# A change to a kernel

A Trainium2 kernel in raw Bass. Each change is traced through the code before it is run; then its result is given, and at the end why.

## The inputs

From the reference program:

~~~python
D_MODEL = 1024
BATCH = 1
SEQ = 256
DEPTH = 1
PLE_DIM = 256
EPS = 1e-6
LRU_WIDTH = 1024
LRU_BLOCKS = 8
LRU_BLOCK = LRU_WIDTH // LRU_BLOCKS
LRU_CONV = 4
LRU_C = 8.0
N_HEADS = 8
HEAD_DIM = 128
N_KV_HEADS = 2
GROUP = N_HEADS // N_KV_HEADS
ATTN_WIDTH = N_HEADS * HEAD_DIM
KV_WIDTH = N_KV_HEADS * HEAD_DIM
IDX_HEADS = 8
IDX_DIM = 64
TOPK_MAX = 256
Q_BLOCK = 128
N_BUCKETS = 32
MAX_DISTANCE = 128
D_FF = 3072
FFN_CONV = 3
IN_SPLITS = (LRU_WIDTH, LRU_WIDTH, ATTN_WIDTH, KV_WIDTH, KV_WIDTH,
             IDX_HEADS * IDX_DIM, IDX_DIM, IDX_HEADS, D_MODEL, D_MODEL)
IN_WIDTH = sum(IN_SPLITS)
CHUNK = 64
LEFT_CHUNKS = 8
BAND = (LEFT_CHUNKS + 1) * CHUNK
NEG = -1e30
A_HEADS = 8
A_HEAD_DIM = 64
A_WIDTH = A_HEADS * A_HEAD_DIM
REL_CLIP = 128
B_HEADS = 4
B_HEAD_DIM = 64
B_V_DIM = 2 * B_HEAD_DIM
B_QK_WIDTH = B_HEADS * 2 * B_HEAD_DIM
B_WIDTH = B_HEADS * B_V_DIM
T5_BUCKETS = 32
T5_MAX_DIST = 128
N_BRANCH = 2
D_FF_2 = 2816
_drawn_inputs = setup_inputs
def setup_inputs(seed=0):
    out = dict(first_inputs(seed))
    for name, value in second_inputs(seed + 1).items():
        if name != "x":
            out[name + "_2"] = value
    return out
def setup_inputs(seed=0):
    import zlib
    import numpy as np
    out = dict(_drawn_inputs(seed))
    spreads = {}
    factors = {'lru_conv_b': 3.221,
     'lru_ba': 64.0,
     'lru_bx': 40.198,
     'q_norm': 7.33,
     'k_norm': 8.0,
     'ffn_conv_b': 8.0,
     'ple_norm': 6.156,
     'ffn1_norm_2': 3.158,
     'b_gate_2': 8.0,
     'rel_bias_a_2': 22.392,
     'lambda_q2_2': 45.432,
     'lambda_k2_2': 200.0,
     'subln_g_2': 3.654,
     'ffn2_norm_2': 3.857,
     'lambda_k1_2': 2.898}
    for name, (base, spread) in spreads.items():
        noise = np.random.default_rng([zlib.crc32(name.encode()), seed]).standard_normal(out[name].shape)
        drawn = base * np.exp(spread * noise) if base else spread * noise
        out[name] = __import__('jax').numpy.asarray(drawn.astype(out[name].dtype))
    for name, factor in factors.items():
        out[name] = (out[name] * factor).astype(out[name].dtype)
    return out
~~~

## The kernel

This version passes the check below. Parts that the changes do not touch are left out, as marked.

~~~python
import math
from contextlib import ExitStack
import numpy as np
import concourse.bass as bass
from concourse import mybir
F32 = mybir.dt.float32
F32R = mybir.dt.float32r
ACT = mybir.ActivationFunctionType
ALU = mybir.AluOpType
AX = mybir.AxisListType.X
P = 128
T = 256
D = 1024
K = D // P
# ... lines 15 to 19 left out
H1, H2 = F1 // P, F2 // P
# ... lines 21 to 33 left out
U, FIRST_GROUP, LAST_READER, UNIT_NAME = {}, [], [], []
for _name, _n in UNIT_COUNTS:
    U[_name] = len(FIRST_GROUP)
# ... lines 37 to 46 left out
READ_BY = {e: [0] for e in "AD"}
# ... lines 48 to 67 left out
HI, _at = {}, 0
for _name, _n in [("N0", K), ("MRG1", 4), ("N1", K), ("N2", K), ("N3", K), ("N4", K), ("MRG2", 4), ("N5", K)]:
    HI[_name] = _at
# ... lines 71 to 90 left out
for _e, _work in {6: dict(S=(6, 7)), 7: dict(S=(8,), T=(6,)), 8: dict(S=(9,), T=(7,), O=(6,)),
                  9: dict(S=(10,), T=(8,), O=(7,)), 10: dict(S=(11,), T=(9,), O=(8,)), 11: dict(T=(10,), O=(9,)),
                  12: dict(S=(12, 13), T=(11,), O=(10,)), 13: dict(S=(14,), O=(11,)), 14: dict(S=(15,), T=(12,)),
                  15: dict(S=(16,), O=(12,)), 16: dict(S=(17,), T=(13,)), 17: dict(O=(13,)),
                  18: dict(T=(14,)), 19: dict(O=(14,))}.items():
# ... lines 96 to 102 stand in the diff
    f = np.float32
    rel = np.arange(REL) - 255
    dist = np.maximum(-rel, 0)
    large = 16 + (np.log(np.maximum(dist, 1).astype(f) / f(16)) / f(math.log(8)) * f(16)).astype(np.int32)
# ... lines 107 to 109 left out
    both = np.where(rel > 0, 16, 0) + np.where(n < 8, n, np.minimum(large, 15))
    buckets = np.arange(32)[:, None]
    return np.concatenate([buckets == causal[None], buckets == both[None]], axis=1).astype(f)
def build(nc, A, onehots, out):
    with ExitStack() as ctx:
        def sb(name, shape, dt=F32):
            return ctx.enter_context(nc.sbuf_tensor(name, shape, dt))
        def sem(name):
            return ctx.enter_context(nc.semaphore(name))
# ... lines 119 to 122 left out
        xh = sb("xh", [P, K, T], F32R)
        xl = sb("xl", [P, K, T], F32R)
        hh = sb("hh", [P, H1, T], F32R)
        hl = sb("hl", [P, H1, T], F32R)
        page_x = sb("page_x", [P, K, T])
        page_g = sb("page_g", [P, K, T])
        page_y = sb("page_y", [P, K, T])
        page_q = sb("page_q", [P, K, T])
# ... lines 131 to 137 left out
        root = sb("root", [P, 512])
# ... lines 139 to 155 left out
        banks = [ctx.enter_context(nc.psum_tensor(f"bank{i}", [P, 512], F32)) for i in range(8)]
        lin = banks[0:3]
        down = banks[3:5]
        score_bank = banks[3:5]
        turn_bank, o_bank, stat_bank = banks[5], banks[6], banks[7]
# ... lines 161 to 168 left out
        lgate, prod = page_g, page_g
# ... lines 170 to 188 left out
        def param(name, r=0):
            c = COLUMN[name] + r
            return prm[:, c:c + 1] if isinstance(c, int) else prm[:, bass.ds(c, 1)]
        x_loaded = [sem("x_loaded0"), sem("x_loaded1")]
        gain_loaded, gain_turned, gain_ready = sem("gain_loaded"), sem("gain_turned"), sem("gain_ready")
        p_loaded, prm_loaded, misc_loaded = sem("p_loaded"), sem("prm_loaded"), sem("misc_loaded")
        loaded = [sem(f"loaded{i}") for i in range(RING)]
        rounded = sem("rounded")
        rest = sem("rest")
        mm_done = sem("mm_done")
        read_a, read_d = sem("read_a"), sem("read_d")
        lo_done = sem("lo_done")
        late_lows = sem("late_lows")
        hi_done = sem("hi_done")
        consts = sem("consts")
        x_turned, x_copied = sem("x_turned"), sem("x_copied")
        prm_turned, prm_ready = sem("prm_turned"), sem("prm_ready")
        p_turned, p_ready = sem("p_turned"), sem("p_ready")
        tab_mm, tab_sb, tab_out, clip_loaded, clip_ready = sem("tab_mm"), sem("tab_sb"), sem("tab_out"), sem("clip_loaded"), sem("clip_ready")
        bias_in = [sem(f"bias_in{i}") for i in range(3)]
        bias_masked = sem("bias_masked")
        sq_done, stat_done, root_done, diag_done, inv_done = (
            sem("sq_done"), sem("stat_done"), sem("root_done"), sem("diag_done"), sem("inv_done"))
        xn_done, xh_done = sem("xn_done"), sem("xh_done")
        hsq, hstat, hroot, hdiag, hinv, hnorm = sem("hsq"), sem("hstat"), sem("hroot"), sem("hdiag"), sem("hinv"), sem("hnorm")
        s_done, relu_done, logit_done, exp_done, prob_done = sem("s_done"), sem("relu_done"), sem("logit_done"), sem("exp_done"), sem("prob_done")
        score_acc, masked, topk_done, mask_done = sem("score_acc"), sem("masked"), sem("topk_done"), sem("mask_done")
        tr_done, pt_done, o_done, oh_done, ol_done, ob_ready = (
            sem("tr_done"), sem("pt_done"), sem("o_done"), sem("oh_done"), sem("ol_done"), sem("ob_ready"))
        dve_seq, act_seq, pool_seq = sem("dve_seq"), sem("act_seq"), sem("pool_seq")
        tap_done, gelu_done, lru_y, yh_done = sem("tap_done"), sem("gelu_done"), sem("lru_y"), sem("yh_done")
        wi_turned, wi_ready, ki_twice = sem("wi_turned"), sem("wi_ready"), sem("ki_twice")
        ob_copied = sem("ob_copied")
        lru_exp, lru_sq, lru_m2, lru_mult, lru_h, lru_ix = (
# ... lines 223 to 228 stand in the diff
        ple_mul = sem("ple_mul")
        lam_ready = sem("lam_ready")
        fin_turned, fin_copied, stored = sem("fin_turned"), sem("fin_copied"), sem("stored")
        block = ctx.enter_context(nc.Block())
        def group(u):
            return FIRST_GROUP[u]
        @block.sync
        def _(sp):
# ... lines 237 to 242 left out
            def load(u, pieces, i3=0):
                if u >= RING:
                    sp.wait_ge(rest, u - RING + 1 + 3 * i3)
                for dst, src in pieces(raw[:, u % RING, :]):
                    sp.dma_start(dst, src).then_inc(loaded[u % RING], LOADED // PIECES[0])
# ... lines 248 to 253 left out
            def small_loads():
                for t, rows in enumerate(PARAM_ROWS[1:], 1):
                    r = 0
                    for name, n in rows:
# ... lines 258 to 260 left out
                        src = a.rearrange("l (r p) -> (l r) p", p=P) if len(a.shape) == 2 else a.rearrange("(r p) -> r p", p=P)
                        sp.dma_start(prow[r:r + n, t, :], src).then_inc(prm_loaded, 16)
# ... lines 263 to 317 left out
            def load_down(name, w, parts):
                wv = A[w][0].rearrange("(k p) n -> p k n", p=P)
                with sp.Fori(0, K) as c:
                    k0 = 0
# ... lines 322 to 356 left out
        def o_view(t, bank=None):
# ... lines 358 to 367 left out
            src = (o_bank if t < 12 or bank is not None else ob_raw(t))[part, 0:nh * P].rearrange("p (n t) -> p n t", n=nh)
            return part, tiles, slice(i * P, i * P + P), src
        @block.scalar
        def _(act):
            def round_unit(u, i3=0):
                act.wait_ge(loaded[u % RING], LOADED * (u // RING + 1) + LOADED * i3)
                if u >= RING:
                    act.wait_ge(mm_done, group(u - RING + 1) + 3 * i3)
                w = width(u)
                act.activation(wh[:, u % RING, 0:w], raw[:, u % RING, 0:w], ACT.Copy).then_inc(rounded, 1)
            def group_done(g, i3=0):
                act.wait_ge(mm_done, g + 1 + 3 * i3)
            def evac(g, dst, src=None, func=ACT.Copy, **kw):
                group_done(g)
                act.activation(dst, lin[g % 3][:, :] if src is None else src, func, **kw).then_inc(read_a, 1)
            def square_x(event, value, k0, nk):
                act.wait_ge(event, value)
                act.activation(squares[:, k0:k0 + nk, :], x[:, k0:k0 + nk, :], ACT.Square).then_inc(sq_done, 1)
            def preload(func):
                act.activation(scrap[:, :], ones[:, 0:1], func)
            def rms_root(n):
                act.wait_ge(stat_done, n + 1)
                for i in range(2):
# ... lines 391 to 396 stand in the diff
            act.dma_start(prow[0:8, 0, :], A["mix_norm"].rearrange("l (r p) -> (l r) p", p=P)).then_inc(gain_loaded, 16)
            act.wait_ge(consts, CONSTS)
            preload(ACT.Sqrt)
            for e in range(4):
                square_x(x_copied, e + 1, 2 * e, 2)
            act.wait_ge(gain_turned, 1)
            act.activation(prm[:, 0:8], score_bank[1][:, 0:8], ACT.Copy).then_inc(gain_ready, 1)
            round_unit(0)
# ... lines 405 to 411 left out
            act.activation(prm[:, c:PARAM_START[4]], score_bank[0][:, c:PARAM_START[4]], ACT.Copy, scale=0.5).then_inc(prm_ready, 1)
            group_done(0)
            act.activation(kidx[0:72, :], lin[0][0:72, 0:T], ACT.Copy).then_inc(read_a, 1)
            act.wait_ge(tab_mm, 1)
            act.activation(table[:, :], turn_bank[0:8, 0:REL], ACT.Copy).then_inc(tab_sb, 1)
# ... lines 417 to 419 left out
            act.activation(pT[:, :, :], score_bank[1][:, :], ACT.Copy).then_inc(p_ready, 1)
            act.wait_ge(wi_turned, 1)
            act.activation(wi_s[:, :], stat_bank[:, 0:16], ACT.Copy, scale=8 ** -0.5).then_inc(wi_ready, 1)
# ... lines 423 to 428 left out
            act.activation(table[0:4, :], o_bank[0:4, 0:REL], ACT.Copy).then_inc(tab_sb, 1)
# ... lines 430 to 466 left out
            def o_high(t):
                part, tiles, tok, src = o_view(t)
# ... lines 469 to 473 left out
            def first_tap(m):
                g = group(U[f"LX{m}"])
                group_done(g)
                for s in range(2):
                    n = 2 * m + s
                    act.activation(conv[:, n, :], lin[g % 3][:, s * T:(s + 1) * T], ACT.Identity, bias=param("lru_conv_b", n),
                                   scale=param("lru_conv_w", 24 + n)).then_inc(tap_done, 1)
# ... lines 481 to 535 left out
            def lru_tanhs(b, blocks):
                if b == 1 and 0 in blocks:
                    act.wait_ge(lo_done, LO["Y0"] + 2)
                for n in blocks:
# ... lines 540 to 542 left out
                    act.activation(li[:, n, :], lin[g % 3][:, T:2 * T], ACT.Tanh, bias=param("lru_bx", 4 * b + n),
                                   scale=0.5).then_inc(read_a, 1)
# ... lines 545 to 571 left out
            for m in range(4):
# ... lines 573 to 585 left out
                elif m == 1:
                    act.wait_ge(read_a, READ_BY["A"][group(U["LG3"]) + 1])
# ... lines 588 to 595 left out
            for m in range(4):
# ... lines 597 to 600 left out
                evac(group(U["GB"] + m), gate_b[:, 2 * m:2 * m + 2, :], func=ACT.Tanh, scale=0.5)
# ... lines 602 to 604 left out
            y_high(1)
            for u in range(U["YB"], U["WO"]):
                round_unit(u + 2)
            def merged_high(n, page):
# ... lines 609 to 647 stand in the diff
                    one(r, 0, r < n_hidden - 1)
            def ffn_down(name, n):
                preload(ACT.Sqrt)
                def square(c, i2, xc, slot):
                    act.wait_ge(read_d, READ_BY["D"][group(U[name]) + 3 * c + 3] + i2)
                    act.activation(squares[:, slot:slot + 1, :], xc, ACT.Square).then_inc(sq_done, 1)
                for r in range(3):
                    round_unit(U[name] + r + 2)
                square(0, 0, x[:, 0:1, :], 0)
                with act.Fori(0, 3) as c2:
                    for s in range(2):
                        for r in range(3):
                            round_unit(U[name] + 3 * s + r + 5, c2 * 2)
                        act.wait_ge(added, ADDED[n] + s - 1 + c2 * 2)
                        square(s + 1, c2 * 2, x[:, bass.ds(c2 * 2 + s + 1, 1), :], 1 + s)
                for u in range(U[name] + 23, U[name] + 26):
# ... lines 664 to 670 stand in the diff
                evac(group(U["PR"]) + m, page_g[:, 2 * m:2 * m + 2, :])
            norm_high(2)
            for m in range(2, 4):
                evac(group(U["PR"]) + m, page_g[:, 2 * m:2 * m + 2, :])
            round_unit(U["PR"] + 2)
            for m in range(4):
                round_unit(U["PG"] + m + 2)
# ... lines 678 to 689 stand in the diff
            va_in, vb_in = (v.rearrange("p (i d) -> p i d", i=2) for v in (va, vb))
            for e in range(20):
                u = U["QA"] + e
                round_unit(u + 2)
                g = group(u)
                m = e % 2
                bank = lin[g % 3]
# ... lines 697 to 700 left out
                elif e < 10:
                    if e == 6:
                        act.wait_ge(lo_done, LO["N4"] + POOL_LOWS)
                    evac(g, page_y[:, 2 * (e - 6):2 * (e - 6) + 2, :])
                else:
# ... lines 706 to 708 left out
                    act.activation(page[:, r + 1, :], bank[:, T:2 * T], ACT.Tanh, bias=param("b_gate_2", 2 * (e - 12) + 1),
                                   scale=0.5).then_inc(read_a, 1)
# ... lines 711 to 715 left out
                for t in MIX2[e].get("O", ()):
                    if t >= 12:
# ... lines 718 to 721 left out
                        act.activation(ob_raw(t), o_bank[:, 0:w], ACT.Copy).then_inc(ob_copied, 1)
                for a in MIX2[e].get("S", ()):
                    exps(a)
            round_unit(U["BA"] + 2)
            head_root(5, stat_bank, 8)
            for u in range(U["BA"] + 1, U["WO2"]):
                if u == U["BA"] + 2:
                    for t in (12, 13, 14):
# ... lines 730 to 739 stand in the diff
            for f in range(4):
                act.wait_ge(fin_turned, f + 1)
                h, i = f // 2, f % 2
                act.activation(xtok[:, i, h * 512:(h + 1) * 512], fin_banks[f][:, :], ACT.Copy, scale=rms[:, i:i + 1]).then_inc(fin_copied, 1)
        @block.gpsimd
        def _(pool):
# ... lines 746 to 752 left out
            def split_norm(n, name):
                for k in range(POOL_LOWS):
                    pool.wait_ge(xh_done, HI[name] + k + 1)
                    pool.tensor_tensor(xl[:, k, :], squares[:, k, :], xh[:, k, :].bitcast(F32), ALU.subtract).then_inc(lo_done, 1)
# ... lines 757 to 768 left out
            def split(high, low, src):
                pool.tensor_copy(high, src).then_inc(hi_done, 1)
                seq[0] += 1
                pool.wait_ge(hi_done, seq[0])
                pool.tensor_tensor(low, src, high.bitcast(F32), ALU.subtract).then_inc(lo_done, 1)
# ... lines 774 to 787 left out
            def split_hidden(name, n_hidden):
                base = seq[0]
                def one(r, i):
                    j = r + 3 * i if isinstance(i, int) else None
                    pool.wait_ge(read_d, READ_BY["D"][group(U[name]) + r + 1] + 3 * i)
                    if j is None:
                        high, low = hh[:, bass.ds(i * 3 + r, 1), :], hl[:, bass.ds(i * 3 + r, 1), :]
                    else:
                        high, low = hh[:, j:j + 1, :], hl[:, j:j + 1, :]
                    src = prod[:, r % 3:r % 3 + 1, :]
                    pool.tensor_copy(high, src).then_inc(hi_done, 1)
                    pool.wait_ge(hi_done, base + r + 1 + 3 * i)
                    pool.tensor_tensor(low, src, high.bitcast(F32), ALU.subtract).then_inc(lo_done, 1)
# ... lines 801 to 825 left out
            pool.wait_ge(mm_done, group(U["PR"]) - 2)
# ... lines 827 to 839 left out
        def _(dve):
# ... lines 841 to 847 left out
            def rest_unit(u, i3=0):
                dve.wait_ge(rounded, u + 1 + 3 * i3)
                w = width(u)
                s = u % RING
                dve.tensor_tensor(wl[:, s, 0:w], raw[:, s, 0:w], wh[:, s, 0:w].bitcast(F32), ALU.subtract).then_inc(rest, 1)
            def rest_half(u, s, signal):
# ... lines 854 to 872 stand in the diff
            rest_unit(0)
            dve.wait_ge(gain_ready, 1)
            normalize(0)
            rest_unit(1)
            dve.wait_ge(misc_loaded, 16 * 7)
            for v in range(2):
                n = mark(dve.tensor_tensor(lamp[:, v, :], lamv[:, 2 * v, :], lamv[:, 2 * v + 1, :], ALU.mult))
# ... lines 880 to 882 left out
            dve.tensor_copy(clip_table[:, 0:127], clip_table[:, 127:128].to_broadcast([8, 127])).then_inc(clip_ready, 1)
# ... lines 884 to 889 left out
            def add_scores(n):
# ... lines 891 to 893 left out
                for m, h in enumerate(heads):
                    src, s = logit[:, n % 2, m * w:(m + 1) * w], score[:, i, 0:w]
# ... lines 896 to 914 left out
            def find_top(i, rounds):
                w = P * (i + 1)
                for r in rounds:
                    src = score[:, i, 0:w] if r == 0 else work[:, 0:w]
# ... lines 919 to 983 left out
            def probs(a):
# ... lines 985 to 992 left out
                else:
                    need(mark(dve.tensor_scalar(r, r, lam[:, 5:6], None, ALU.mult)))
                    dve.wait_ge(prob_done, a)
                    first = logit[:, (a - 1) % 4, :].rearrange("p (n k) -> p n k", n=nh)
# ... lines 997 to 1000 left out
            def o_low(t):
                part, tiles, tok, src = o_view(t)
# ... lines 1003 to 1005 left out
            def conv4(m):
# ... lines 1007 to 1009 left out
                for j in (2, 1, 0):
                    for s in range(2):
                        n, lag = 2 * m + s, 3 - j
# ... lines 1013 to 1084 left out
            def gated(name, m, page):
                g = group(U[name]) + m
                dve.wait_ge(mm_done, g + 1)
                part = page[:, 2 * m:2 * m + 2, :].rearrange("p a t -> p (a t)")
                dve.scalar_tensor_tensor(out=part, in0=part, scalar=1.0, in1=lin[g % 3][:, :], op0=ALU.add,
                                         op1=ALU.mult).then_inc(read_d, 1)
            def merge(n, m, page, name):
                dve.wait_ge(read_d, READ_BY["D"][group(U[name]) + m + 1])
                dve.tensor_tensor(page[:, 2 * m:2 * m + 2, :], page[:, 2 * m:2 * m + 2, :], page_x[:, 2 * m:2 * m + 2, :],
                                  ALU.add).then_inc(merged_done, 1)
            for m in range(4):
                rest_unit(U["YB"] + m + 2)
                gated("YB", m, page_x)
            for m in range(4):
# ... lines 1099 to 1105 stand in the diff
                    bank = lin[group(u) % 3]
                    if m < 3:
                        part = x[:, 2 * m:2 * m + 2, :].rearrange("p a t -> p (a t)")
# ... lines 1109 to 1144 stand in the diff
                    one(r, 0, r < n_hidden - 1)
            def ffn_down(name, scale):
                g = group(U[name])
                def add(c, bank, xc):
                    dve.scalar_tensor_tensor(out=xc, in0=bank, scalar=scale, in1=xc, op0=ALU.mult, op1=ALU.add).then_inc(read_d, 1)
                with dve.Fori(0, 3) as c2:
                    for s in range(2):
                        for r in range(3):
                            rest_unit(U[name] + 3 * s + r + 2, c2 * 2)
                        dve.wait_ge(mm_done, g + 3 * s + 3 + 6 * c2)
                        add(s, down[s][:, 0:T], x[:, bass.ds(c2 * 2 + s, 1), :].rearrange("p a t -> p (a t)"))
                for c in (6, 7):
                    for u in range(U[name] + 3 * c + 2, U[name] + 3 * c + (5 if c == 6 else 4)):
                        if u < N_UNITS:
                            rest_unit(u)
                    dve.wait_ge(mm_done, g + 3 * c + 3)
# ... lines 1161 to 1167 stand in the diff
            rest_unit(U["PR"] + 2)
            for m in range(4):
                part, pr = page_x[:, 2 * m:2 * m + 2, :], page_g[:, 2 * m:2 * m + 2, :]
                dve.wait_ge(read_a, READ_BY["A"][group(U["PG"] + m) + 1])
                for n, (a, b) in enumerate(((0, 2),) if m < 3 else ((0, 1), (1, 2))):
                    at = 2 * (m + n)
                    dve.tensor_tensor(part[:, a:b], part[:, a:b], pr[:, a:b], ALU.mult).then_inc(ple_mul, 1)
                    dve.wait_ge(ple_mul, at + 1)
                    xp = x[:, 2 * m + a:2 * m + b, :]
# ... lines 1177 to 1187 stand in the diff
            dve.wait_ge(bias_masked, 2)
            dve.wait_ge(act_seq, 4)
            for e in range(20):
                rest_unit(U["QA"] + e + 2)
# ... lines 1192 to 1200 left out
            dve.wait_ge(read_a, READ_BY["A"][group(U["BA"])])
            for e in range(4):
                if e:
                    rest_unit(U["BA"] + e + 2)
                if e == 1:
                    head_norm(5, page_q[:, 0:2, :].rearrange("p a t -> p (a t)"), gsub[:, :], stat_bank)
                    head_norm(6, page_q[:, 2:4, :].rearrange("p a t -> p (a t)"), gsub[:, :], turn_bank)
                    for t in (12, 13, 14):
                        o_low(t)
                name, page = (("BA", page_g), ("BB", page_x))[e // 2]
                for m in (2 * (e % 2), 2 * (e % 2) + 1):
# ... lines 1212 to 1221 stand in the diff
                dve.tensor_scalar(page_g[:, k, :], x[:, k, :], param("final_norm_2", k), None, ALU.mult).then_inc(xn_done, 1)
            dve.wait_ge(root_done, 7)
            dve.reciprocal(rms[:, :], rms[:, :]).then_inc(inv_done, 1)
        @block.tensor
        def _(pe):
            mm = pe.matmul
            def three(ps, slot, w0, high, low, first, last):
                w = wh[:, slot, w0:w0 + P]
                mm(ps, w, high, start=first, stop=False)
                mm(ps, w, low, start=False, stop=False)
                return mm(ps, wl[:, slot, w0:w0 + P], high, start=False, stop=last)
            def bank_free(g):
                if g >= 3 and LAST_READER[g - 3] != "-":
                    e = LAST_READER[g - 3]
# ... lines 1236 to 1248 stand in the diff
                if per == 1 and k >= POOL_LOWS:
                    pe.wait_ge(late_lows, (K - POOL_LOWS) * NORM_INDEX[name] + k - POOL_LOWS + 1)
                elif k % per == 0:
                    pe.wait_ge(lo_done, LO[name] + k // per + 1)
            def first_pairs(u, name, per=1):
                unit_ready(u)
                if name in EARLY:
                    pe.wait_ge(early_half, EARLY[name])
                else:
                    unit_ready(u + 1)
                for v in (u, u + 1):
                    bank_free(group(v))
                for k in range(K):
                    if k % per == 0:
                        pe.wait_ge(xh_done, HI[name] + k // per + 1)
                    for v in (u, u + 1):
                        for j, w in ((0, wh), (1, wl)):
                            mm(lin[group(v) % 3][:, 0:T], w[:, v % RING, k * 256:k * 256 + P], xh[:, k, :],
                               start=(k == 0 and j == 0), stop=False)
                half_pair(u, 0, (1,), lambda k: low_ready(name, k, per))
                half_pair(u, 1).then_inc(mm_done, 1)
                unit_ready(u + 1)
                half_pair(u + 1, 0, (1,))
                half_pair(u + 1, 1).then_inc(mm_done, 1)
            def pair(u, i3=0, free=True):
                unit_ready(u, i3)
                g = group(u)
                if free:
                    bank_free(g)
                half_pair(u, 0)
                half_pair(u, 1).then_inc(mm_done, 1)
            def tokens(u):
# ... lines 1281 to 1292 left out
                ins.then_inc(mm_done, 1)
            def sum_tile(square, first, last):
                for i in range(2):
                    ins = mm(sum_banks[i][:, 0:1], square[:, i * P:(i + 1) * P], ones[:, 0:1], start=first, stop=last)
                return ins
            def sum_squares(event, k0, nk):
                pe.wait_ge(sq_done, event)
                for k in range(k0, k0 + nk):
# ... lines 1301 to 1311 stand in the diff
                sum_tile(squares[:, 7, :], False, True).then_inc(stat_done, 1)
            def sum_added_down(n, part):
                if part == 0:
                    pe.wait_ge(added, ADDED[n] + 6)
# ... lines 1316 to 1319 left out
            def spread_inv(n):
                pe.wait_ge(diag_done, n + 1)
                mm(stat_bank[:, 0:T], ones[:, 0:P], root[:, 0:T], start=True, stop=True).then_inc(inv_done, 1)
# ... lines 1323 to 1328 left out
            def head_spread(n, diagonals, bank=stat_bank):
# ... lines 1330 to 1332 left out
                mm(bank[:, :], ones[:, 0:P], diagonals, start=True, stop=True).then_inc(hinv, 1)
# ... lines 1334 to 1336 left out
            def keep_clock(n, u):
                for _ in range(n):
                    mm(turn_bank[:, 0:T], wh[:, u % RING, 0:P], wh[:, u % RING, 0:T], start=True, stop=True)
# ... lines 1340 to 1479 left out
            def lru_gates(b):
                u = U[f"RI{b}"]
                unit_ready(u)
                for n in range(4):
# ... lines 1484 to 1489 left out
                    ins.then_inc(mm_done, 1)
# ... lines 1491 to 1503 left out
            def hidden_pair(u, t0, lows=None):
# ... lines 1505 to 1511 left out
                ins.then_inc(mm_done, 1)
# ... lines 1513 to 1517 left out
                hidden_pair(U["YA"] + m, 8)
            def out_product(name, parts, n):
                for m in range(4):
                    if m == 0:
# ... lines 1522 to 1537 stand in the diff
                        pair(u0 + 3 + r, i, free=False)
                for u in range(u0 + n_hidden // 3 * 3, u0 + n_hidden):
                    pair(u)
            def ffn_down(name, parts, lows, n):
                u0, g0 = U[name], group(U[name])
                def one(c, i6=0):
                    k0 = 0
                    for r, nk in enumerate(parts):
                        u = u0 + 3 * c + r
                        unit_ready(u, i6)
                        if c == 0:
                            pe.wait_ge(lo_done, lows + k0 + nk)
                        for k in range(nk):
                            ins = three(down[c % 2][:, 0:T], u % RING, k * P, hh[:, k0 + k, :], hl[:, k0 + k, :],
                                        k0 + k == 0, k0 + k == sum(parts) - 1)
                        ins.then_inc(mm_done, 1)
                        k0 += nk
                one(0)
                one(1)
                with pe.Fori(0, 2) as i:
                    for r in range(2):
                        pe.wait_ge(read_d, READ_BY["D"][g0 + 3 * r + 3] + 2 * i)
                        one(2 + r, 2 * i)
                for c in (6, 7):
                    pe.wait_ge(read_d, READ_BY["D"][g0 + 3 * (c - 2) + 3])
# ... lines 1563 to 1570 left out
            for m in range(4):
# ... lines 1572 to 1577 left out
                ins.then_inc(mm_done, 1)
                if m == 0:
                    sum_added_down(2, 1)
                if m == 1:
                    spread_inv(2)
            pe.wait_ge(early_half, EARLY["N2"])
            bank_free(group(U["PG"]))
            half_pair(U["PG"], 0, (0, 2), lambda k: pe.wait_ge(xh_done, HI["N2"] + k + 1))
            half_pair(U["PG"], 0, (1,), lambda k: low_ready("N2", k))
            unit_ready(U["PG"])
# ... lines 1588 to 1594 stand in the diff
                u = U["QA"] + e
                if e in (4, 5, 10, 11):
                    tokens(u)
                elif e == 0:
                    unit_ready(u)
                    keep_clock(10, u)
                    spread_inv(4)
# ... lines 1602 to 1605 left out
                if e == 6:
                    pe.wait_ge(read_a, READ_BY["A"][group(U["VA"] + 2)])
                if e == 12:
                    pe.wait_ge(read_a, READ_BY["A"][group(U["VB"] + 2)])
# ... lines 1610 to 1615 left out
            def branch(u, t0, between=None):
                unit_ready(u)
                for m in range(2):
# ... lines 1619 to 1626 left out
                    ins.then_inc(mm_done, 1)
# ... lines 1628 to 1670 left out
~~~

## The check

Each version is built for the chip and then run in the instruction-level simulator with its race detector on. The run must end, and the outputs must be finite and agree with the reference within bounds. A version can fail by a data race, a semaphore race, a deadlock, NaN or inf, wrong values, a read of memory that it has not written, or a refusal by the build. The simulator fills memory that was never written with NaN and refuses most reads of bytes that still belong to an earlier tile.

## Change 1, to the kernel above

~~~diff
--- before.py
+++ after.py
@@ -96,7 +96,8 @@
     MIX2[_e] = _work
 CONSTS = 4
 HI_POOL = 0
-EARLY = {f"N{n}": n for n in range(1, 6)}
+EARLY = {"N2": 1, "N4": 2}
+UNSCALED = {1: (0, 16), 3: (1, 14), 5: (2, 14)}
 NORM_INDEX = {f"N{n}": n for n in range(6)}
 NORMS = ["mix_norm", "ffn_norm", "ple_norm", "ffn1_norm_2", "mix_norm_2", "ffn2_norm_2", "final_norm_2"]
 def bucket_one_hots():
@@ -223,6 +224,9 @@
             sem("lru_exp"), sem("lru_sq"), sem("lru_m2"), sem("lru_mult"), sem("lru_h"), sem("lru_ix"))
         merged_done = sem("merged_done")
         early_half = sem("early_half")
+        ux_high, ux_low = sem("ux_high"), sem("ux_low")
+        inv_copied = sem("inv_copied")
+        scaled = sem("scaled")
         added = sem("added")
         last_add = sem("last_add")
         last_tap, taps, act_done = sem("last_tap"), sem("taps"), sem("act_done")
@@ -391,6 +395,9 @@
                     ins = act.activation(rms[:, i:i + 1], sum_banks[i][:, 0:1], ACT.Sqrt, bias=eps[:, :], scale=1.0 / D)
                 ins.then_inc(root_done, 1)
             def norm_high(n):
+                if n in UNSCALED:
+                    act.wait_ge(inv_done, n + 1)
+                    act.activation(root[:, T:2 * T], stat_bank[:, 0:T], ACT.Copy).then_inc(inv_copied, 1)
                 for k in range(K):
                     act.wait_ge(xn_done, K * n + k + 1)
                     act.activation(xh[:, k, :], squares[:, k, :], ACT.Copy).then_inc(xh_done, 1)
@@ -609,39 +616,54 @@
                 for m in range(4):
                     act.wait_ge(merged_done, 4 * n + m + 1)
                     act.activation(xh[:, 2 * m:2 * m + 2, :], page[:, 2 * m:2 * m + 2, :], ACT.Copy).then_inc(xh_done, 1)
-            def out_squares(name):
+            def unscaled_high(n, k0, nk):
+                for k in range(k0, k0 + nk):
+                    act.activation(hh[:, UNSCALED[n][1] + k, :], x[:, k, :], ACT.Copy, scale=param(NORMS[n], k)).then_inc(ux_high, 1)
+            def last_tiles(n, event6, value6, event7, value7):
+                act.wait_ge(event6, value6)
+                unscaled_high(n, 6, 1)
+                act.wait_ge(event7, value7)
+                unscaled_high(n, 7, 1)
+                square_x(event6, value6, 6, 1)
+                square_x(event7, value7, 7, 1)
+            def out_squares(name, n):
                 preload(ACT.Sqrt)
                 for m in range(4):
                     round_unit(U[name] + m + 2)
                     if m < 3:
                         square_x(read_d, READ_BY["D"][group(U[name] + m) + 1], 2 * m, 2)
-                square_x(last_add, 1 if name == "WO" else 2, 6, 1)
-                square_x(read_d, READ_BY["D"][group(U[name] + 3) + 1], 7, 1)
+                        unscaled_high(n, 2 * m, 2)
+                last_tiles(n, last_add, 1 if name == "WO" else 2, read_d, READ_BY["D"][group(U[name] + 3) + 1])
             merged_high(0, page_q)
-            out_squares("WO")
+            out_squares("WO", 1)
+            round_unit(U["UP1"] + 2)
             rms_root(1)
             norm_high(1)
-            def ffn_up(name, func, n_hidden):
-                def one(r, i, more=True):
+            def ffn_up(name, func, n_hidden, n):
+                def one(r, i, more=True, first=None):
                     u = U[name] + r
                     conv_too = func == ACT.Gelu_apprx_tanh
-                    group_done(group(u), i)
+                    if first is None:
+                        group_done(group(u), i)
+                        src = lin[group(u) % 3][:, 0:T]
+                    else:
+                        act.wait_ge(scaled, first)
+                        src = page_q[:, 2 * r, :]
                     if conv_too:
                         j = r if isinstance(i, int) else i * 3 + r
-                        act.activation(page_x[:, r % 3, :], lin[group(u) % 3][:, 0:T], ACT.Identity,
+                        act.activation(page_x[:, r % 3, :], src, ACT.Identity,
                                        bias=param("ffn_conv_b", j), scale=param("ffn_conv_w", j + 48)).then_inc(last_tap, 1)
                     if more:
                         round_unit(u + 3, i)
                     if conv_too:
                         act.wait_ge(taps, 2 * (r + 1) + 6 * i)
                         src = page_x[:, r % 3, :]
-                    else:
-                        src = lin[group(u) % 3][:, 0:T]
                     act.activation(page_x[:, 3 + r % 3, :], src, func).then_inc(act_done, 1)
-                round_unit(U[name] + 2)
                 preload(func)
+                for r in range(3):
+                    one(r, 0, first=2 * UNSCALED[n][0] + r + 1 if r < 2 else None)
                 loops = (n_hidden - 3) // 3
-                with act.Fori(0, loops) as i:
+                with act.Fori(1, loops) as i:
                     for r in range(3):
                         one(r, i)
                 for r in range(3 * loops, n_hidden):
@@ -664,7 +686,7 @@
                     if u < N_UNITS:
                         round_unit(u)
                 square(7, 0, x[:, 7:8, :], 3)
-            ffn_up("UP1", ACT.Gelu_apprx_tanh, H1)
+            ffn_up("UP1", ACT.Gelu_apprx_tanh, H1, 1)
             ffn_down("DN1", 2)
             rms_root(2)
             for m in range(2):
@@ -678,12 +700,13 @@
                 evac(group(U["PG"] + m), page_x[:, 2 * m:2 * m + 2, :], func=ACT.Sigmoid)
                 if m < 3:
                     square_x(ple_mul, 2 * m + 2, 2 * m, 2)
+                    unscaled_high(3, 2 * m, 2)
             preload(ACT.Sqrt)
-            square_x(ple_mul, 8, 6, 1)
-            square_x(ple_mul, 10, 7, 1)
+            last_tiles(3, ple_mul, 8, ple_mul, 10)
+            round_unit(U["UP2"] + 2)
             rms_root(3)
             norm_high(3)
-            ffn_up("UP2", ACT.Silu, H2)
+            ffn_up("UP2", ACT.Silu, H2, 3)
             ffn_down("DN2", 4)
             rms_root(4)
             norm_high(4)
@@ -730,10 +753,11 @@
                         o_high(t)
                 round_unit(u + 2)
             merged_high(1, page_g)
-            out_squares("WO2")
+            out_squares("WO2", 5)
+            round_unit(U["UP3"] + 2)
             rms_root(5)
             norm_high(5)
-            ffn_up("UP3", ACT.Silu, H2)
+            ffn_up("UP3", ACT.Silu, H2, 5)
             ffn_down("DN3", 6)
             rms_root(6)
             act.wait_ge(inv_done, 7)
@@ -854,19 +878,40 @@
                 dve.wait_ge(rounded, u + 1)
                 part = [t[:, u % RING, :].rearrange("p (k n) -> p k n", n=256)[:, :, s * P:(s + 1) * P] for t in (wl, raw, wh)]
                 dve.tensor_tensor(part[0], part[1], part[2].bitcast(F32), ALU.subtract).then_inc(signal, 1)
-            def normalize(n):
+            def norm_diag(n):
                 dve.wait_ge(root_done, n + 1)
                 need(mark(dve.reciprocal(rms[:, :], rms[:, :])))
                 diag = root[:, 0:T].rearrange("p (i t) -> p i t", i=2)
                 dve.tensor_tensor(diag, ident[:, :].unsqueeze(1).to_broadcast([P, 2, P]),
                                   rms[:, :].unsqueeze(2).to_broadcast([P, 2, P]), ALU.mult).then_inc(diag_done, 1)
-                dve.wait_ge(inv_done, n + 1)
+            def norm_tiles(n):
+                if n in UNSCALED:
+                    dve.wait_ge(inv_copied, UNSCALED[n][0] + 1)
+                    inv = root[:, T:2 * T]
+                else:
+                    dve.wait_ge(inv_done, n + 1)
+                    inv = stat_bank[:, 0:T]
                 for k in range(K):
                     dve.scalar_tensor_tensor(out=squares[:, k, :], in0=x[:, k, :], scalar=param(NORMS[n], k),
-                                             in1=stat_bank[:, 0:T], op0=ALU.mult, op1=ALU.mult).then_inc(xn_done, 1)
+                                             in1=inv, op0=ALU.mult, op1=ALU.mult).then_inc(xn_done, 1)
                 for k in range(POOL_LOWS, K):
                     dve.wait_ge(xh_done, HI[f"N{n}"] + k + 1)
                     dve.tensor_tensor(xl[:, k, :], squares[:, k, :], xh[:, k, :].bitcast(F32), ALU.subtract).then_inc(late_lows, 1)
+            def normalize(n):
+                norm_diag(n)
+                norm_tiles(n)
+            def unscaled_low(n, k0, nk):
+                j, t0 = UNSCALED[n]
+                for k in range(k0, k0 + nk):
+                    dve.wait_ge(ux_high, 8 * j + k + 1)
+                    dve.scalar_tensor_tensor(out=hl[:, t0 + k, :], in0=x[:, k, :], scalar=param(NORMS[n], k),
+                                             in1=hh[:, t0 + k, :].bitcast(F32), op0=ALU.mult, op1=ALU.subtract).then_inc(ux_low, 1)
+            def norm_behind(n, u):
+                unscaled_low(n, 6, 2)
+                rest_unit(u + 1)
+                norm_diag(n)
+                rest_unit(u + 2)
+                norm_tiles(n)
             for e in range(4):
                 dve.wait_ge(x_turned, e + 1)
                 dve.tensor_copy(x[:, 2 * e:2 * e + 2, :], turned_x[e][:, :]).then_inc(x_copied, 1)
@@ -1099,7 +1144,7 @@
                 rest_unit(U["YA"] + m + 2)
                 gated("YA", m, page_q)
                 merge(0, m, page_q, "YA")
-            def add_out(name):
+            def add_out(name, n):
                 for m in range(4):
                     u = U[name] + m
                     dve.wait_ge(mm_done, group(u) + 1)
@@ -1109,36 +1154,44 @@
                         dve.scalar_tensor_tensor(out=part, in0=bank[:, :], scalar=0.5, in1=part, op0=ALU.mult,
                                                  op1=ALU.add).then_inc(read_d, 1)
                         rest_unit(u + 2)
+                        unscaled_low(n, 2 * m, 2)
                     else:
                         for s, signal in ((0, last_add), (1, read_d)):
                             part = x[:, 6 + s, :]
                             dve.scalar_tensor_tensor(out=part, in0=bank[:, s * T:(s + 1) * T], scalar=0.5, in1=part,
                                                      op0=ALU.mult, op1=ALU.add).then_inc(signal, 1)
-                        rest_half(u + 2, 0, early_half)
-            add_out("WO")
-            normalize(1)
-            rest_half(U["UP1"] + 1, 1, rest)
-            def ffn_up(name, n_hidden, acts, lows, with_conv):
-                def one(r, i, more=True):
+            add_out("WO", 1)
+            norm_behind(1, U["UP1"])
+            def ffn_up(name, n_hidden, acts, lows, with_conv, n):
+                def one(r, i, more=True, first=False):
                     u = U[name] + r
                     bank = lin[group(u) % 3]
+                    gate, up = bank[:, 0:T], bank[:, T:2 * T]
                     j = r if isinstance(i, int) else i * 3 + r
+                    if first:
+                        dve.wait_ge(mm_done, group(u) + 1)
+                        dve.wait_ge(inv_copied, UNSCALED[n][0] + 1)
+                        both = page_q[:, 2 * r:2 * r + 2, :]
+                        dve.tensor_tensor(both, bank[:, :].rearrange("p (s t) -> p s t", s=2),
+                                          root[:, T:2 * T].unsqueeze(1).to_broadcast([P, 2, T]), ALU.mult).then_inc(scaled, 1)
+                        gate, up = page_q[:, 2 * r, :], page_q[:, 2 * r + 1, :]
                     if with_conv:
                         dve.wait_ge(last_tap, r + 1 + 3 * i)
                         c = page_x[:, r % 3, :]
                         for lag in (1, 2):
                             if lag == 2:
                                 dve.wait_ge(taps, 2 * r + 1 + 6 * i)
-                            dve.scalar_tensor_tensor(out=c[:, lag:T], in0=bank[:, 0:T - lag], scalar=param("ffn_conv_w", j + 24 * (2 - lag)),
+                            dve.scalar_tensor_tensor(out=c[:, lag:T], in0=gate[:, 0:T - lag], scalar=param("ffn_conv_w", j + 24 * (2 - lag)),
                                                      in1=c[:, lag:T], op0=ALU.mult, op1=ALU.add).then_inc(taps, 1)
                     if more:
                         rest_unit(u + 3, i)
                     dve.wait_ge(act_done, acts + r + 1 + 3 * i)
                     dve.wait_ge(lo_done, LO[lows] + r - 2 + 3 * i)
-                    dve.tensor_tensor(prod[:, r % 3, :], bank[:, T:2 * T], page_x[:, 3 + r % 3, :], ALU.mult).then_inc(read_d, 1)
-                rest_unit(U[name] + 2)
+                    dve.tensor_tensor(prod[:, r % 3, :], up, page_x[:, 3 + r % 3, :], ALU.mult).then_inc(read_d, 1)
+                for r in range(3):
+                    one(r, 0, first=r < 2)
                 loops = (n_hidden - 3) // 3
-                with dve.Fori(0, loops) as i:
+                with dve.Fori(1, loops) as i:
                     for r in range(3):
                         one(r, i)
                 for r in range(3 * loops, n_hidden):
@@ -1161,7 +1214,7 @@
                     add(c, down[c % 2][:, 0:T], x[:, c, :])
                 if U[name] + 25 < N_UNITS:
                     rest_half(U[name] + 25, 0, early_half)
-            ffn_up("UP1", H1, 0, "H1", True)
+            ffn_up("UP1", H1, 0, "H1", True, 1)
             ffn_down("DN1", 1.0)
             normalize(2)
             rest_half(U["PG"], 1, rest)
@@ -1177,11 +1230,9 @@
                     dve.tensor_tensor(xp, xp, part[:, a:b], ALU.add).then_inc(ple_mul, 1)
                 if m < 3:
                     rest_unit(U["PG"] + m + 2)
-                else:
-                    rest_half(U["PG"] + m + 2, 0, early_half)
-            normalize(3)
-            rest_half(U["UP2"] + 1, 1, rest)
-            ffn_up("UP2", H2, H1, "H2", False)
+                    unscaled_low(3, 2 * m, 2)
+            norm_behind(3, U["UP2"])
+            ffn_up("UP2", H2, H1, "H2", False, 3)
             ffn_down("DN2", 0.5)
             normalize(4)
             rest_half(U["QA"] + 1, 1, rest)
@@ -1212,10 +1263,9 @@
                     gated(name, m, page)
                     if e >= 2:
                         merge(1, m, page_g, "BB")
-            add_out("WO2")
-            normalize(5)
-            rest_half(U["UP3"] + 1, 1, rest)
-            ffn_up("UP3", H2, H1 + H2, "H3", False)
+            add_out("WO2", 5)
+            norm_behind(5, U["UP3"])
+            ffn_up("UP3", H2, H1 + H2, "H3", False, 5)
             ffn_down("DN3", 0.5)
             for k in range(K):
                 dve.wait_ge(read_d, READ_BY["D"][group(U["DN3"])] + k + 1)
@@ -1236,13 +1286,13 @@
                     pe.wait_ge(read_a if e == "A" else read_d, READ_BY[e][g - 2])
             def unit_ready(u, i3=0):
                 pe.wait_ge(rest, u + 1 + 3 * i3)
-            def half_pair(u, s, passes=(0, 1, 2), before=None):
+            def half_pair(u, s, passes=(0, 1, 2), before=None, high=xh, low=xl, t0=0):
                 for k in range(K):
                     if before:
                         before(k)
                     for j in passes:
                         w = (wl if j == 2 else wh)[:, u % RING, k * 256 + s * P:k * 256 + s * P + P]
-                        ins = mm(lin[group(u) % 3][:, s * T:(s + 1) * T], w, (xl if j == 1 else xh)[:, k, :],
+                        ins = mm(lin[group(u) % 3][:, s * T:(s + 1) * T], w, (low if j == 1 else high)[:, t0 + k, :],
                                  start=(k == 0 and j == 0), stop=(k == K - 1 and j == passes[-1] and 1 in passes))
                 return ins
             def low_ready(name, k, per=1):
@@ -1301,11 +1351,22 @@
                     ins = sum_tile(squares[:, k, :], k == 0, k == K - 1)
                 if k0 + nk == K:
                     ins.then_inc(stat_done, 1)
-            def sum_added(n, u):
+            def first_two(u, n):
+                j, t0 = UNSCALED[n]
+                x_parts = dict(high=hh, low=hl, t0=t0)
+                unit_ready(u)
+                bank_free(group(u))
+                half_pair(u, 0, before=lambda k: pe.wait_ge(ux_low, 8 * j + k + 1), **x_parts)
+                sum_added(n)
+                half_pair(u, 1, **x_parts).then_inc(mm_done, 1)
+                spread_inv(n)
+                unit_ready(u + 1)
+                bank_free(group(u + 1))
+                half_pair(u + 1, 0, **x_parts)
+                half_pair(u + 1, 1, **x_parts).then_inc(mm_done, 1)
+            def sum_added(n):
                 pe.wait_ge(added, ADDED[n] + 5)
                 sum_tile(squares[:, 0, :], True, False)
-                unit_ready(u)
-                keep_clock(8, u)
                 pe.wait_ge(sq_done, SQ[n] + 4)
                 sum_tile(squares[:, 6, :], False, False)
                 pe.wait_ge(sq_done, SQ[n] + 5)
@@ -1522,16 +1583,17 @@
                         first_pairs(U[name], parts, 2)
                     elif m > 1:
                         pair(U[name] + m)
-                sum_added(n, U[name] + 4)
             out_product("WO", "MRG1", 1)
             def ffn_up(name, n_hidden, norm, n):
                 u0, g0 = U[name], group(U[name])
-                unit_ready(u0)
-                keep_clock(10, u0)
-                spread_inv(n)
-                keep_clock(10, u0)
-                first_pairs(u0, norm)
-                pair(u0 + 2)
+                first_two(u0, n)
+                def split(k):
+                    pe.wait_ge(xh_done, HI[norm] + k + 1)
+                    low_ready(norm, k)
+                unit_ready(u0 + 2)
+                bank_free(group(u0 + 2))
+                half_pair(u0 + 2, 0, before=split)
+                half_pair(u0 + 2, 1).then_inc(mm_done, 1)
                 with pe.Fori(0, n_hidden // 3 - 1) as i:
                     for r in range(3):
                         pe.wait_ge(read_d, READ_BY["D"][g0 + r + 1] + 3 * i)
@@ -1588,7 +1650,6 @@
             half_pair(U["PG"], 1).then_inc(mm_done, 1)
             for m in range(1, 4):
                 pair(U["PG"] + m)
-            sum_added(3, U["UP2"])
             ffn_up("UP2", H2, "N3", 3)
             ffn_down("DN2", (8, 7, 7), LO["H2"], 4)
             for e in range(20):
~~~

### Trace

1. Hunks in order.
 - `EARLY` shrinks to N2 and N4. `UNSCALED` gives a semaphore ordinal and a first hidden tile per norm.
 - Four semaphores are added: `ux_high`, `ux_low`, `inv_copied`, `scaled`.
 - ACT `norm_high` copies `stat_bank[:, 0:T]` into `root[:, T:2T]`.
 - ACT gains `unscaled_high` and `last_tiles`. `ffn_up` is peeled, reading `page_q` for two trips. `round_unit(U[UP*]+2)` moves earlier.
 - DVE `normalize` is split, with `unscaled_low` and `norm_behind` added. `add_out` and the PLE loop drop `rest_half`. `ffn_up` scales two banks into `page_q`.
 - PE `half_pair` takes its operands as arguments. `first_two` replaces `first_pairs` for N1, N3, N5, and `sum_added` moves inside it.

2. `early_half`. Remaining printed increments are the `rest_half(U[name] + 25, 0, early_half)` calls of DN1 and DN2; DN3's is behind `< N_UNITS`. The printed waits are N2 at 1 and N4 at 2 through `first_pairs` membership. N1, N3 and N5 no longer reach `first_pairs`. Counts agree.

3. Hidden tile bounds. `xh`/`xl` have 8 tiles. `hh` and `hl` have H1 tiles; `READ_BY`, `j + 48` and `24 * (2 - lag)` put H1 at 24, and DN2's parts (8, 7, 7) put H2 at 22. N1 uses tiles 16..23, N3 and N5 use 14..21. In bounds.

4. Does Pool overwrite those tiles while PE still reads them? Pool writes hidden tile 14 or 16 after `read_d` for that tile. That product follows the matching unit's `mm_done`, and u0 and u0+1 precede it on PE. The Trainium skill's TensorE page states that matmuls complete in program order, so the reads of `hh`/`hl` by `first_two` are over.

5. Who writes the tiles before PE reads? For k, ACT does `activation(hh[:, t0+k], x[:, k], Copy, scale=param)` and increments `ux_high`. DVE waits `8*j + k + 1`, writes `hl = x*g - hh`, increments `ux_low`. PE waits `8*j + k + 1` in the first half pair. Totals: 8 per norm, so N1 covers 1..8, N3 9..16, N5 17..24. ACT program order: WO m=0 tiles 0,1, then 2,3, then 4,5, then 6, 7. DVE's order is the same.

6. Is x finished when ACT reads it? For m<3 the call follows `square_x`, which waits `read_d` (or `ple_mul` 2m+2). Tile 6 waits `last_add` and tile 7 `read_d`; in PLE, `at` is 6 then 8, so values 8 and 10 match tiles 6 and 7. DVE reads its own x only after ACT saw that semaphore.

7. Weight units. RING is 3, since `one` rounds u+3 after group u. DVE: m=2 of WO gives `rest_unit(WO+4)` = UP1; `norm_behind` gives UP1+1 and UP1+2; the peeled trips give 3, 4, 5; the Fori starts at i=1 and gives 6, 7, 8. ACT rounds WO+2..WO+5, then UP1+2, then the same. No unit is missed or doubled. In PG, m=2 ends at PG+4 = UP2 and the sequence repeats.

8. Can the engines lock? PE u0 first half needs `ux_low` 8 (DVE after ACT `last_tiles`), which need only WO products.
 - `sum_added` then needs squares 6 and 7, issued by ACT straight after.
 - ACT `round_unit(UP1+2)` needs WO m=3 done, which is past.
 - `rms_root` needs `stat_done`, incremented inside `first_two`.
 - DVE `rest_unit(UP1+1)` needs the rounding already issued; `norm_diag` needs `root_done`.
 - PE `spread_inv` needs `diag_done`; ACT copies after `inv_done`; DVE continues on `inv_copied`.
 - `rest_unit(u+2)` on DVE needs only ACT's rounding ahead of `rms_root`.
 No cycle appears.

9. Peeled trips. DVE r=0 waits `mm_done` group(u0)+1, scales, `scaled`=1; ACT waits 1, convolves, rounds UP1+3 (needs group u0 done), waits `taps` 2. DVE waits `last_tap` 1, adds two taps, rests UP1+3, waits `act_done`, multiplies. Trip r=1 uses `scaled` 2; N3 uses 3, 4 and N5 5, 6. Trip r=2 uses the normalized unit and the bank. For H2 = 22, loops is 6: trips i=1..5 cover r 3..17, the tail 18..21. H1 = 24: loops 7, 3..20, tail 21..23.

10. Same-engine read after write on DVE: `gate` and `up` from `page_q` are read after `last_tap` or `act_done`, each raised by ACT after it waited `scaled`. That is a semaphore round trip, as the VectorE page demands. `norm_diag` keeps `need(mark(...))`.

11. Is `page_q` free? Trips write tiles 0..3. For N1 the earlier reader is `merged_high(0, page_q)` and the low split; PE waited on the results before WO, and DVE saw WO's `mm_done`. For N5, `head_norm` used tiles 0..3, and their splits feed products before WO2. For N3 no printed line keeps data in `page_q`.

12. `root[:, T:2T]` is columns 256..511 of a [P, 512] tile; `norm_diag` writes 0..255. Head diagonals may use the second half, but their PE reads precede `inv_done` in program order. `inv_copied` reaches 1, 2, 3 against waits 1, 2, 3.

13. Removed `inv_done` wait before DVE writes `squares`: `inv_copied` follows ACT's `inv_done`, and PE's sums precede `spread_inv`. Covered. The next PE write to `stat_bank`, the sum in `sum_added_down`, waits `added`, which follows squares that ACT issues after its copy.

14. PSUM. `first_two` runs `sum_added` between the halves of one bank. Half 0 ends before half 1's `start` clears the bank's bits, so data stays and nothing adds to half 0 again. `bank_free` holds for u0, u0+1 and u0+2. DVE reads bank u0 while PE writes the next two banks. ACT does not read the first two banks.

15. Values: the scale per token multiplies columns, so multiplying gate and up by the spread inverse after the product equals normalizing before it. The column gain is inside `hh` and `hl`. The convolution uses the scaled gate, bias unscaled. Correct.

16. Operands: ACT Copy with a column scale is used elsewhere (`rms[:, i:i+1]`); DVE takes one PSUM input plus SBUF; F32R destinations are written by ACT and DVE directly. No SBUF tensor is added.

17. Earlier aliases of `hh`/`hl` in the mixers, and Pool's work after `mm_done >= group(PR) - 2`, lie in omitted lines. At that count only DN1's first part of c=7 is certainly done, tiles 0..7; the printed lines show no use of tiles 14..21 there.

18. Forecast: no certain fault follows. The riskiest new access is the early write of `hh`/`hl` before WO finishes; later hidden writes are closed by `read_d` behind `mm_done`, and the reads by `ux_low`. A hidden alias is the remaining doubt; a pass is expected.

Verdict before the run: it passes the check (chance of passing: 77 in 100).

### Result

The version passed the check.

## Why change 1 passed

A near version failed with a data race:

~~~text
PsumBankConflict: PSUM bank conflict (core 0): Activation READ(bank7) and the earlier DVE READ(bank7) both use PSUM bank 7, partitions 0-31, and nothing orders them: the earlier instruction is DVE instruction #255 and engine Activation is only synchronized with DVE instructions through #246.
[cut]
~~~

From that version to this one:

~~~diff
--- before.py
+++ after.py
@@ -886,8 +886,13 @@
                                   rms[:, :].unsqueeze(2).to_broadcast([P, 2, P]), ALU.mult).then_inc(diag_done, 1)
             def norm_tiles(n):
-                dve.wait_ge(inv_done, n + 1)
+                if n in UNSCALED:
+                    dve.wait_ge(inv_copied, UNSCALED[n][0] + 1)
+                    inv = root[:, T:2 * T]
+                else:
+                    dve.wait_ge(inv_done, n + 1)
+                    inv = stat_bank[:, 0:T]
                 for k in range(K):
                     dve.scalar_tensor_tensor(out=squares[:, k, :], in0=x[:, k, :], scalar=param(NORMS[n], k),
-                                             in1=stat_bank[:, 0:T], op0=ALU.mult, op1=ALU.mult).then_inc(xn_done, 1)
+                                             in1=inv, op0=ALU.mult, op1=ALU.mult).then_inc(xn_done, 1)
                 for k in range(POOL_LOWS, K):
                     dve.wait_ge(xh_done, HI[f"N{n}"] + k + 1)
~~~

The riskiest place is bank 7. `stat_bank` is `banks[7]`, and after `spread_inv` ACT copies it with `act.activation(root[:, T:2 * T], stat_bank[:, 0:T], ACT.Copy).then_inc(inv_copied, 1)`.

In the near version DVE's `norm_tiles` waited only `dve.wait_ge(inv_done, n + 1)`, the event ACT's copy also awaits. It then read `in1=stat_bank[:, 0:T]`. Neither engine waited for the other, so both could read bank 7 at once.

The message reports that kind of pair: an Activation read and DVE read #255, with Activation synchronized only through #246. It names no source line, but only `norm_tiles` differs between the two versions, and its change takes DVE's reads off the bank that ACT's new copy reads.

In the passing version, for n in `UNSCALED`, DVE waits `inv_copied` and reads `root[:, T:2 * T]`, which is SBUF. ACT is then the only one of the two to read that spread from the bank. For other n ACT makes no copy, so DVE's direct read has no such partner.

The deciding rule is in the message and in the Trainium skill's PSUM page: two engines on one bank and quadrant must be ordered, reads against reads included. The page reports an error and wrong data on trn2 for that pairing; neither version is shown on a chip (not run).

The trace in hindsight. The forecast was right, but no step asked whether ACT and DVE read bank 7 together. Step 13 comes nearest: it follows `inv_copied` for the writes to `squares` and the ACT copy for the next PE write. Step 14 treats PSUM through the `lin` banks.

Step 2 is false in "N2 at 1 and N4 at 2 through `first_pairs` membership": N2 is waited on directly, by `pe.wait_ge(early_half, EARLY["N2"])`.

Step 3 lists `READ_BY` among the lines that put H1 at 24; the printed `READ_BY` gives no such number, though the column offsets do.

Steps 11, 12 and 17 rest partly on left-out lines: the low split, the storage of the head diagonals, and the earlier uses of `hh` and `hl`. Step 17's "tiles 0..7" also assumes unprinted parts for DN1. The pass settles these doubts for the simulator only.

To carry over. When a change makes a second engine read a PSUM bank after an event that another engine already waits on, check that the two reads are ordered or that one of them moves to an SBUF copy.
